# Transformer block with differential and top-k sparse attention, Strassen-style MLP

A Trainium2 kernel in Tile, and a series of changes to it. Each change is traced through the code, then its result is given.

The kernel runs a 1024-token block: projections, differential attention, index-scored top-k sparse attention, an output projection and a squared-ReLU MLP. Matrix operands are split into a high and a low part, and the three products in `PASSES` are accumulated in PSUM. The second half is a list of calls queued through `do` with a planned time each; the eight token blocks, the Strassen-style up products `P1` to `P7` and the down products are interleaved in it. Pools are opened and closed as the phases change, for example `my`, which gives way to `mp2` and `up` in `open_up`, and `up`, which gives way to `dn` in `close_up`. Semaphores and slot waits are generated from tile accesses; what the code itself fixes is the order of the calls and the number of slots per tag.

## The inputs

The reference program's inputs, by name, type and shape:

~~~text
x: float32 [1, 1024, 1024]
w_in: float32 [1, 1024, 3656]
w_out: float32 [1, 1024, 1024]
w_up: float32 [1, 1024, 4096]
w_down: float32 [1, 4096, 1024]
g_pre_mix: float32 [1, 1024]
g_post_mix: float32 [1, 1024]
g_pre_mlp: float32 [1, 1024]
g_post_mlp: float32 [1, 1024]
g_diff_sub: float32 [1, 128]
lambda_q1: float32 [1, 64]
lambda_k1: float32 [1, 64]
lambda_q2: float32 [1, 64]
lambda_k2: float32 [1, 64]
~~~

## The kernel

This version passes the check below. Parts that the changes do not touch are left out, as marked.

~~~python
import math
from contextlib import ExitStack
from itertools import chain, cycle, repeat
import numpy as np
import concourse.bass as bass
import concourse.tile as tile
from concourse import mybir
from concourse.masks import make_identity
F32 = mybir.dt.float32
F32R = mybir.dt.float32r
BF16 = mybir.dt.bfloat16
I32 = mybir.dt.int32
AF = mybir.ActivationFunctionType
ALU = mybir.AluOpType
AX = mybir.AxisListType
PSUM = bass.MemoryType.PSUM
DRAM = bass.MemoryType.DRAM
P = 128
D = 1024
S = 1024
NB = S // P
KT = D // P
FF = 4096
HD = 64
NH = 8
NDH = 4
TOPK = 256
EPS = 1e-6
NEGBIG = -3.3e38
MASK = 2.0 ** 100
IDX_SCALE = (8 ** -0.5) * (64 ** -0.5)
LAM_INIT = 0.8 - 0.6 * math.exp(-0.3 * 0)
INV_FREQ = np.array(
# ... lines 34 to 38 left out
def bcast_rows(ap, n):
    return bass.AP(tensor=ap.tensor, offset=ap.offset, ap=[[0, P], [1, n]])
def hybrid_block(ctx, tc, a):
    nc = tc.nc
    V, A, G, T = nc.vector, nc.scalar, nc.gpsimd, nc.tensor
    ld = nc.sync
    dram = ctx.enter_context(tc.tile_pool(name="dram", bufs=1, space=DRAM))
    cst = ctx.enter_context(tc.tile_pool(name="cst", bufs=1, side="left"))
    wp = ctx.enter_context(tc.tile_pool(name="wp", bufs=3, side="left"))
    sm = ctx.enter_context(tc.tile_pool(name="sm", bufs=6, side="left"))
    ps = ctx.enter_context(tc.tile_pool(name="ps", bufs=1, space=PSUM))
    hs = ExitStack()
    hp = hs.enter_context(tc.tile_pool(name="hp", bufs=8, side="left"))
    ats = ExitStack()
    scp = ats.enter_context(tc.tile_pool(name="scp", bufs=1, side="right"))
    at = ats.enter_context(tc.tile_pool(name="at", bufs=1, side="right"))
    p1s = ExitStack()
    p1 = p1s.enter_context(tc.tile_pool(name="p1", bufs=1, side="right"))
    def psS(name):
        return ps.tile([P, 2, 512], F32, tag="s", bufs=2, name=name)
    def psM(name):
        return ps.tile([P, 512], F32, tag="mm", bufs=4, name=name)
    def scratch(name, shape):
        return dram.tile(shape, F32, name=name)
# ... lines 63 to 74 left out
    ident = cst.tile([P, P], F32, name="ident")
    make_identity(nc, ident)
    mhalf = cst.tile([P, 1], F32, name="mhalf")
    V.memset(mhalf, -0.5)
    gt = lambda name: wp.tile([P, D], F32, tag="g", bufs=1, name=name)
    def rstd_of(ss, n, r=None):
        m = sm.tile([P, 1], F32, name="rs_m")
        G.tensor_scalar(m, ss, 1.0 / n, EPS, op0=ALU.mult, op1=ALU.add)
        if r is None:
            r = sm.tile([P, 1], F32, name="rs_r")
        G.tensor_tensor(r, m, mhalf, op=ALU.pow)
        return r
    def hi_act(o, i):
        A.activation(o, i, AF.Copy)
    def cp(eng, o, i):
        if eng is A:
            A.activation(o, i, AF.Copy)
        elif eng is V:
            V.tensor_copy(o, i)
        else:
            G.tensor_scalar(o, i, 1.0, 1.0, op0=ALU.mult, op1=ALU.mult)
    hi_eng = chain([A, A], repeat(G))
    lo_eng = cycle([G, G, V])
    rope_eng = cycle([G, G, A])
    diff_eng = cycle([A, V])
    def hi_next(o, i):
        cp(next(hi_eng), o, i)
    def split_w(src, dst_hi, dst_lo, hi, lo_eng=V):
        st = wp.tile([P, D], F32, tag="wst", bufs=2, name="wst")
        ld.dma_start(st, src)
        hi(dst_hi, st)
        for c in range(0, D, 512):
            lo_eng.tensor_sub(dst_lo[:, c:c + 512], st[:, c:c + 512], dst_hi[:, c:c + 512].bitcast(F32))
    def load_w(src, hi, tag="whl", bufs=3, pool=None, lo_eng=V):
        w = (pool or wp).tile([P, 2, D], F32R, tag=tag, bufs=bufs, name="w_" + tag)
        split_w(src, w[:, 0, :], w[:, 1, :], hi, lo_eng)
        return w
    hT = [[hp.tile([P, 2, S], F32R, tag="big", name=f"hT{g}{p}") for p in range(2)] for g in range(4)]
    g_preT = cst.tile([P, KT], F32, name="g_preT")
    r_pre = cst.tile([P, NB], F32, name="r_pre")
    ones = at.tile([P, S], F32, tag="vt", bufs=3, name="ones")[:, :P]
    V.memset(ones, 1.0)
    cosT = p1.tile([P, S], F32, name="cosT")
    sinT = p1.tile([P, S], F32, name="sinT")
    def hTs(part, kt, t0, t1):
        return hT[kt // 2][part][:, kt % 2, t0:t1]
    PASSES = ((0, 0), (0, 1), (1, 0))
# ... lines 122 to 131 left out
    def rope_mm(name):
        return p1.tile([P, 2, 512], F32, tag="rope", bufs=2, name=name)
    def rope_hl(name):
        return p1.tile([P, 2, 512], F32R, tag="hl", bufs=2, name=name)
# ... lines 136 to 141 left out
            def load(i, grp=grp, box=box):
                box.setdefault("w", []).append(load_w(a["wq"][tile0 + 2 * grp + i], hi_next, lo_eng=next(lo_eng)))
            def mul(o, p, t):
                if scale is None:
                    V.tensor_mul(o, p, t)
                else:
                    V.scalar_tensor_tensor(o, p, scale, t, op0=ALU.mult, op1=ALU.mult)
# ... lines 149 to 177 left out
    def v_split(vt, pv, tb):
        r = r_pre[:, tb:tb + 1]
        A.activation(vt[:, :, 0, :], pv, AF.Copy, scale=r)
        V.scalar_tensor_tensor(vt[:, :, 1, :], pv, r, vt[:, :, 0, :].bitcast(F32), op0=ALU.mult, op1=ALU.subtract)
    def v_pieces(chunk0, heads, dst, chunks=(0, 1)):
# ... lines 183 to 185 left out
        for c in chunks:
# ... lines 187 to 189 left out
            def load(i, c=c, box=box):
                box.setdefault("w", []).append(load_w(a["wv"][chunk0 + c, i], hi_next, lo_eng=next(lo_eng)))
            def piece(q, c=c, box=box):
# ... lines 193 to 203 left out
                vt = p1.tile([P, 2 * nh, 2, dv], F32R, tag="hl", bufs=2, name="vt")
# ... lines 205 to 215 left out
        def __init__(self, pieces):
            self.p = pieces
            self.n = 0
            self.run = None
            self.loaded = set()
        def preload(self):
            self._load(2)
        def left(self):
            return sum(1 for k, _ in self.p[self.n:] if k == "mm")
        def _load(self, upto):
            for j in range(min(upto, len(self.p))):
                if self.p[j][0] == "load" and j not in self.loaded:
                    self.loaded.add(j)
                    self.p[j][1]()
# ... lines 230 to 243 left out
        def step(self):
            while self.part():
                pass
# ... lines 247 to 251 left out
    NK = HD + 8
    NV = 256 + NK
# ... lines 254 to 263 left out
    for kt in range(KT):
        if kt % 3 == 0:
            grp[kt // 3] = wp.tile([P, 2, D], F32R, tag="whl", bufs=3, name="wv0")
            wst = at.tile([P, D], F32, tag="kst", bufs=3, name="wst0")
        w = grp[kt // 3][:, :, (kt % 3) * NV:(kt % 3 + 1) * NV]
        ws = wst[:, (kt % 3) * NV:(kt % 3 + 1) * NV]
        xs = at.tile([P, S], F32, tag=("P", "pt")[kt % 2], bufs=3, name="xs")
# ... lines 271 to 290 left out
    csk = at.tile([P, NB, 2, HD], F32, tag="vt", bufs=3, name="csk")
    widx = cst.tile([P, NB, 8], F32, name="widx")
    mk_ = rope_mm("mmk").rearrange("p a (b c) -> p a b c", c=HD)
    def x_row(tb):
        xt = at.tile([P, D], F32, tag=("P", "pt")[tb % 2], bufs=3, name="xt")
# ... lines 296 to 298 left out
        junk = at.tile([P, D], BF16, tag="jk", bufs=1, name="junk")
        ss = sm.tile([P, 1], F32, name="ss")
        A.activation(junk, xt, AF.Square, accum_out=ss)
        rstd_of(ss, D, r_pre[:, tb:tb + 1])
    def v0_end(q):
        vt = p1.tile([P, 2, 2, 2, P], F32R, tag="hl", bufs=2, name="vt")
# ... lines 305 to 325 left out
    def r_half(t0):
        p = psM("pr")
        for j in range(4):
            rb = at.tile([P, P], F32, tag="ot", bufs=2, name="rb")
# ... lines 330 to 351 left out
    wsgn = cst.tile([P, NB, 8], F32, name="wsgn")
    wabs = cst.tile([P, NB, 8], F32, name="wabs")
    A.activation(wsgn, widx, AF.Sign)
    A.activation(wabs, widx, AF.Abs)
    tri = scp.tile([P, S], BF16, name="tri")
# ... lines 357 to 359 left out
    def seg(n):
        n = max(n, 256)
        return [(0, n)] if n <= 512 else [(0, n // 2), (n // 2, n)]
    def s_view(s, n):
        return s[:, 0, :n] if n <= 512 else s[:, :, :n // 2]
    def f_view(t, n):
        return t[:, :n] if n <= 512 else t[:, :n].rearrange("p (a b) -> p a b", a=2)
    for _ in range(10):
        dense.step()
    KI = []
    for part in range(2):
        t = at.tile([P, S], F32R, tag="kst", bufs=3, name=f"KI{part}")
# ... lines 372 to 374 left out
    TBS = ((3, 5, 6), (2, 4, 7))
    score = {}
    def idx_unit(i, ist, hook=None):
        n = (i + 1) * P
        Q = at.tile([P, NH, P], F32R, tag="pt", bufs=3, name="QI")
        ld.dma_start(Q.bitcast(F32), q_i_d[:, :, i * P:(i + 1) * P].rearrange("h c t -> c h t"))
        sc = scp.tile([P, n], F32, name=f"score{i}")
        score[i] = sc
        for h in range(NH):
# ... lines 384 to 387 left out
            r = at.tile([P, S], F32, tag="P", bufs=3, name="rl")
# ... lines 389 to 401 left out
    NT = len(TBS[0])
    ON_DVE = (0,)
    nvec, vbits = [], []
    for gr in range(2):
        nv = cst.tile([P, NT], F32, name=f"nvec{gr}")
# ... lines 407 to 409 left out
        vbits.append(cst.tile([P, NT], I32, name=f"vbits{gr}"))
    cnt = lambda name: sm.tile([P, NT], F32, tag="cnt", bufs=4, name=name)
    junk_b = lambda: at.tile([P, S], BF16, tag="jk", bufs=1, name="jk")
    junk_d = lambda: at.tile([P, 512], BF16, tag="jkd", bufs=1, name="jkd")
    def count_dve(gr, op, thr):
        c = cnt("cn")
        for j, i in enumerate(TBS[gr]):
            n = (i + 1) * P
            V.tensor_scalar(junk_b()[:, :n], score[i], thr if isinstance(thr, float) else thr[:, j:j + 1], None,
                            op0=op, op1=ALU.add, accum_out=c[:, j:j + 1])
        return c
    def topk_start(gr):
        c = count_dve(gr, ALU.is_ge, 0.0)
        V.tensor_scalar(vbits[gr], c, TOPK - 0.5, -1.0, op0=ALU.is_lt, op1=ALU.mult)
    def topk_round(gr, b):
        v = vbits[gr]
        t = sm.tile([P, NT], I32, tag="tb", bufs=3, name="tbits")
# ... lines 427 to 436 left out
        m = sm.tile([P, NT], I32, tag="mi", bufs=2, name="mi")
        V.tensor_tensor(m, f, nvec[gr], op=ALU.is_le)
        V.scalar_tensor_tensor(v, m, b, v, op0=ALU.logical_shift_left, op1=ALU.bitwise_xor)
    def topk_end(gr):
        v = vbits[gr]
        d = sm.tile([P, NT], I32, tag="dd", bufs=2, name="dd")
        V.tensor_scalar(d, v, 0.0, -2.0, op0=ALU.is_lt, op1=ALU.mult)
        V.tensor_scalar(d, d, 1.0, None, op0=ALU.add)
        c2 = sm.tile([P, NT], I32, tag="c2", bufs=2, name="c2")
# ... lines 446 to 450 left out
    def topk_mask1(gr, j):
# ... lines 452 to 454 left out
        se = at.tile([P, 2, S], BF16, tag="pt", bufs=3, name="te")
        s_, e_ = se[:, 0, :n], se[:, 1, :n]
        u_ = at.tile([P, S], F32, tag="pt", bufs=3, name="tu")[:, :n]
# ... lines 458 to 464 left out
    def topk_mask2(gr, j):
        i = TBS[gr][j]
        n = (i + 1) * P
        s_, e_, u_, f = mk[i]
        V.tensor_scalar(s_, s_, 0.0, MASK, op0=ALU.is_ge, op1=ALU.mult)
        V.scalar_tensor_tensor(u_, u_, f[:, 2:3], e_, op0=ALU.is_le, op1=ALU.mult)
        V.scalar_tensor_tensor(score[i], u_, -MASK, s_, op0=ALU.mult, op1=ALU.add)
    def seq(gr):
        r = [lambda: topk_start(gr)]
        r += [lambda b=b: topk_round(gr, b) for b in range(30, -1, -1)]
        r.append(lambda: topk_end(gr))
        for j in range(NT):
            r += [lambda j=j: topk_mask1(gr, j), lambda j=j: topk_mask2(gr, j)]
        return r
    seqs = [seq(0), seq(1)]
    nh_ = [0]
    def hook(inst):
        nh_[0] += 1
        if nh_[0] % 6 == 1:
            with tc.issue_after(inst.ins):
                seqs[0].pop(0)()
# ... lines 486 to 498 left out
    lam4 = cst.tile([P, 4, HD], F32, name="lam4")
    for j, nm in enumerate(("lambda_q1", "lambda_k1", "lambda_q2", "lambda_k2")):
        ld.dma_start(lam4[:, j, :], bcast_rows(a[nm], HD))
    ls = cst.tile([P, 4], F32, name="ls")
# ... lines 503 to 506 left out
    neglam = cst.tile([P, 1], F32, name="neglam")
    V.tensor_sub(neglam, ls[:, 3:4], ls[:, 2:3])
    V.tensor_scalar(neglam, neglam, -LAM_INIT, None, op0=ALU.add)
    g_sub = cst.tile([P, P], F32, name="g_sub")
# ... lines 511 to 521 left out
    def one_p():
        np_[0] += 1
        if np_[0] % 4 == 0:
            return gt("pg")
        return at.tile([P, S], F32, tag="P", bufs=3, name="p1")
    def two_p(wide):
        if wide:
            t = wp.tile([P, 2, S], F32, tag="whl", bufs=3, name="p2")
            return [t[:, 0, :], t[:, 1, :]]
        return [one_p() for m in range(2)]
    diff_kv = {}
    anchor = []
    def diff_load(h):
        ks = []
        for m in range(2):
            k = at.tile([P, S], F32R, tag="kst", bufs=3, name="Kd")
# ... lines 538 to 540 left out
        for b in range(2):
            t = at.tile([P, 4, 2 * P], F32R, tag="vt", bufs=3, name="Vd")
# ... lines 543 to 545 left out
    def diff_A(h, i, box):
# ... lines 547 to 550 left out
        Q = at.tile([P, 4, P], F32R, tag="qd", bufs=3, name="Qd")
# ... lines 552 to 554 left out
        st = sm.tile([P, 8], F32, tag="st", bufs=4, name="st")
# ... lines 556 to 564 left out
    def flush(n):
        while len(pvq) > n:
            pvq.pop(0)()
    def diff_groups(h, i, box):
        p, st, v = box["p"], box["st"], box["v"]
        for k0 in range(0, i + 1, 4):
# ... lines 571 to 575 left out
            hl = at.tile([P, 2, 512], F32R, tag="pt", bufs=3, name="pthl")
# ... lines 577 to 590 left out
    def diff_end(h, i, o, st):
        ot = at.tile([P, 2, P], F32, tag="ot", bufs=2, name="ot")
        A.activation(ot[:, 0, :], o[:, P:2 * P], AF.Copy, scale=st[:, 4:5])
        V.scalar_tensor_tensor(ot[:, 1, :], o[:, :P], st[:, 4:5], ot[:, 0, :], op0=ALU.mult, op1=ALU.add)
        ss = sm.tile([P, 1], F32, name="ssd")
# ... lines 596 to 603 left out
    def run_steps(share):
        nonlocal done_steps
        while done_steps < min(len(steps), share ** 0.9 * len(steps)):
            with tc.issue_after(anchor[-3].ins):
                steps[done_steps]()
            done_steps += 1
    LAG = 2
    LEAD = 2
# ... lines 612 to 634 left out
    p2 = p2s.enter_context(tc.tile_pool(name="p2", bufs=1, side="right"))
    mixA = [hp.tile([P, 2, 4, 2 * P], F32R, tag="big", name=f"mixA{g}") for g in range(4)]
    wo = {}
    def load_wo(half):
        wo[half] = [[hp.tile([P, 2, D], F32R, tag="big", name=f"wo{half}{p}{g}") for g in range(2)] for p in range(2)]
        for ct in range(4):
            split_w(a["wo"][half * 4 + ct], wo[half][0][ct // 2][:, ct % 2, :], wo[half][1][ct // 2][:, ct % 2, :], hi_act, (V, (V, G)[ct % 2])[half])
    dsa_kv = {}
    def dsa_load(h):
        k = at.tile([P, S], F32R, tag="kst", bufs=3, name="Ka")
        ld.dma_start(k.bitcast(F32), k_a_d[h])
        v = at.tile([P, NB, P], F32R, tag="vt", bufs=3, name="Va")
        ld.dma_start(v.bitcast(F32), v_a_d[h].rearrange("b p c -> p b c"))
        dsa_kv[h] = k, v
    def dsa_A(h, g, wide, box):
# ... lines 650 to 652 left out
        Q = at.tile([P, 2, 2 * P], F32R, tag="qd", bufs=3, name="Qa")
        src = q_a_d[h, :, 2 * g * P:(2 * g + 2) * P].rearrange("(l d) t -> d l t", l=2)
        for j in range(2):
            ld.dma_start(Q[j * 64:(j + 1) * 64].bitcast(F32), src)
        pp = two_p(wide)
        box.update(pp=pp, v=v)
        for q in range(2):
            i = 2 * g + q
            n = (i + 1) * P
            st = sm.tile([P, 4], F32, tag="st2", bufs=6, name="st2")
# ... lines 663 to 669 left out
    def dsa_groups(h, g, box):
        pp, v = box["pp"], box["v"]
        for g2 in range(g + 1):
# ... lines 673 to 675 left out
            hl = pool.tile([P, 2, 512], F32R, tag="pt", bufs=2 if pool is p2 else 3, name="ptahl")
# ... lines 677 to 701 left out
    def dsa_end(h, g, o):
        ot = at.tile([P, 256], F32, tag="ot", bufs=2, name="ota")
# ... lines 704 to 709 left out
    def outB_load(tb):
        m = p2.tile([P, 512], F32, tag="mb", bufs=2, name="mb")
# ... lines 712 to 715 left out
        hl = p2.tile([P, 2, 512], F32R, tag="mbhl", bufs=2, name="mbhl")
# ... lines 717 to 721 left out
    LEAD = 3
    LAG = 3
    ng = 0
    def outB_all():
        hl = outB_load(0)
        for tb in range(NB):
            for ch in range(2):
# ... lines 729 to 737 left out
                yt = p2.tile([P, 512], F32, tag="yt", bufs=2, name="yt")
                A.activation(yt, p, AF.Copy)
                ld.dma_start(yb_d[tb * P:(tb + 1) * P, ch * 512:(ch + 1) * 512], yt)
                yield
# ... lines 742 to 745 left out
    filler = outB_all()
    total = sum(2 * (2 * g + 1) * 2 + (g + 1) * 8 for _, g in units)
    due = 0.0
    def fill(c):
        nonlocal due
        if ng < 1:
            return
        due += c / total * 192 / 0.88
        while due >= 1:
            due -= 1
            if next(filler, "end") == "end":
                due = -1e9
    def sc_step(gen, nn, q):
        if next(gen, "end") != "end":
            fill(2 * (2 * units[nn][1] + q + 0.5))
    for n in range(len(units) + LEAD):
# ... lines 762 to 787 left out
    def do(t, fn, *args):
        todo.append((t, len(todo), fn, args))
    MM = 0.229
    ms = ExitStack()
    mp = ms.enter_context(tc.tile_pool(name="mp", bufs=1, side="right"))
    sp = ms.enter_context(tc.tile_pool(name="sp", bufs=1, side="right"))
    mys = ExitStack()
    my = mys.enter_context(tc.tile_pool(name="my", bufs=1, side="right"))
    late = {}
    BUFS = {"mp": 5, "hp": 8, "mp2": 4, "dn": 1}
    pool_of = lambda k: {"mp": mp, "hp": hp, **late}[k]
    def big(k, shape, name, dt=F32R):
        return pool_of(k).tile(shape, dt, tag="big", bufs=BUFS[k], name=name)
    H = {}
    def h_tiles(name, k):
        H[name] = [big(k, [P, 4, 512], f"H{name}{p}") for p in range(2)]
    h_tiles("B11", "mp")
    h_tiles("B21", "mp")
    H["B22"] = [mp.tile([P, 4, 512], F32R, tag="ul", bufs=1, name="HB220"), big("mp", [P, 4, 512], "HB221")]
    NP = FF // P // 2
    NCH = NP // 2
    nr = [0]
    def raw(src):
        nr[0] += 1
        pool, bufs = (wp, 2) if nr[0] % 3 else (sp, 1)
        t = pool.tile([P, D], F32, tag="wst", bufs=bufs, name="wst")
        ld.dma_start(t, src)
        return t
    def hi_of(w, src):
        A.activation(w[:, 0], src, AF.Copy)
    def lo_of(w, src):
        V.tensor_sub(w[:, 1], src, w[:, 0].bitcast(F32))
    def split_at(th, tl, box, k, make, src):
        def f():
            box[k] = make()
            hi_of(box[k], src())
        do(th, f)
        do(tl, lambda: lo_of(box[k], src()))
    wbox = [{} for _ in range(NP)]
    whl = lambda: wp.tile([P, 2, D], F32R, tag="whl", bufs=3, name="w_up")
    def up_weights(p, t):
        b = wbox[p]
        do(t["ra"], lambda: b.update(ra=raw(a["wu"][2 * p])))
        do(t["rb"], lambda: b.update(rb=raw(a["wu"][2 * p + 1])))
        def s_tile():
            if p == 0:
                b["s"] = my.tile([P, 4, 512], F32, tag="su", bufs=1, name="su0")
            else:
                b["s"] = big("hp", [P, 4, 512], "su", F32)
        s = lambda i: b["s"][:, i, :]
        ra = lambda i: b["ra"][:, i * 512:(i + 1) * 512]
        rb = lambda i: b["rb"][:, i * 512:(i + 1) * 512]
        do(t["s"], s_tile)
        do(t["s"], lambda: V.tensor_add(s(2), rb(0), rb(1)))
        do(t["s"] + 0.01, lambda: V.tensor_sub(s(1), ra(0), rb(0)))
        do(t["s"] + 0.02, lambda: V.tensor_sub(s(0), s(2), ra(0)))
        do(t.get("s4", t["s"] + 0.03), lambda: V.tensor_sub(s(3), ra(1), s(0)))
        split_at(*t["w1"], b, "w1", whl, lambda: b["ra"])
        split_at(*t["w2"], b, "w2", whl, lambda: b["s"][:, 0:2, :].rearrange("p a b -> p (a b)"))
        split_at(*t["w3"], b, "w3", whl, lambda: b["s"][:, 2:4, :].rearrange("p a b -> p (a b)"))
        split_at(*t["w4"], b, "w4", lambda: wp.tile([P, 2, 512], F32R, tag="g", bufs=1, name="w_a22"), lambda: rb(1))
    WHERE = {"A11": ("w1", 0), "A12": ("w1", 1), "S2": ("w2", 0), "S3": ("w2", 1),
             "S1": ("w3", 0), "S4": ("w3", 1), "A22": ("w4", 0)}
    def up_mm(o, p, l, h, first, last):
        k, i = WHERE[l]
        w = wbox[p][k][:, :, i * 512:(i + 1) * 512].rearrange("p l (k c) -> p l k c", k=4)
        for kt in range(4):
            for j, (pw, ph) in enumerate(PASSES):
                T.matmul(o, w[:, pw, kt, :], H[h][ph][:, kt, :], start=(first and kt == 0 and j == 0),
                         stop=(last and kt == 3 and j == 2), skip_group_check=True)
    g_post = gt("g_post")
    g_mlp = my.tile([P, D], F32, tag="g_mlp", bufs=1, name="g_mlp")
    ld.dma_start(g_post, bcast_rows(a["g_post_mix"], D))
    do(-1.5, lambda: ld.dma_start(g_mlp, bcast_rows(a["g_pre_mlp"], D)))
    junk = lambda name: my.tile([P, D], BF16, tag="r", bufs=1, name=name)
    M = 7.6
    E = 7 * M + 24 * MM
# ... lines 865 to 867 left out
    def block(pos, i):
# ... lines 869 to 871 left out
        def load_y():
            if pos < 2:
                if pos == 0:
                    y01.append(wp.tile([P, 2, D], F32, tag="whl", bufs=3, name="y01"))
                b["y"] = y01[0][:, pos, :]
            else:
                b["y"] = my.tile([P, D], F32, tag="y", bufs=4, name="y")
            ld.dma_start(b["y"], yb_d[row, :])
            b["ss"] = sm.tile([P, 2], F32, name="ss2")
        def load_x():
            b["x"] = my.tile([P, D], F32, tag="x", bufs=2, name="xt2")
            ld.dma_start(b["x"], a["x"][row, :])
# ... lines 884 to 890 left out
        cs = lambda ch: slice(ch * 512, (ch + 1) * 512)
        def add(ch):
            V.tensor_add(b["y"][:, cs(ch)], b["p", ch], b["y"][:, cs(ch)])
        def square(ch):
            A.activation(junk("jk3")[:, :512], b["y"][:, cs(ch)], AF.Square, accum_out=b["ss"][:, ch:ch + 1])
        def rs1():
            sq = sm.tile([P, 1], F32, name="sq2")
            G.tensor_add(sq, b["ss"][:, 0:1], b["ss"][:, 1:2])
            b["r1"] = rstd_of(sq, D)
        def rs2():
            b["r2"] = rstd_of(b["ss3"], D)
        def square2():
            b["ss3"] = sm.tile([P, 1], F32, name="ss3")
            A.activation(junk("jk4"), b["x"], AF.Square, accum_out=b["ss3"])
        def add_x():
            V.tensor_add(b["x"], b["x"], b["y"])
            ld.dma_start(x1_d[row, :], b["x"])
        def tr(ks):
            for k in ks:
                b["t", k] = psM("tr")
                for j in range(4):
                    T.transpose(b["t", k][:, j * P:(j + 1) * P], b["y"][:, k * 512 + j * P:k * 512 + (j + 1) * P], ident)
        fin = pos > NB - 4
        do(t - 3 if pos > 1 else -9 + 0.1 * pos, load_y)
        do(t + 1 if pos else -2, load_x)
        for ch in range(2):
            do(t + ch * 2.8, mm, ch)
            do((t + 3.5, t + 5.6)[ch], add, ch)
            do((t + 4.2, t + 6.3)[ch], square, ch)
        do(t + 7.2, rs1)
# ... lines 921 to 924 left out
        def normed(c):
            V.scalar_tensor_tensor(b["y"][:, c], b["x"][:, c], b["r2"], g_mlp[:, c], op0=ALU.mult, op1=ALU.mult)
        tt = t + (15.2 if fin else 20.7)
        if pos < NB - 1:
            do(t + 13.8, normed, slice(0, D))
            do(tt, tr, (0, 1))
        else:
            for k in range(2):
                do(t + 13.8 + 0.65 * k, normed, cs(k))
                do(tt - 0.6 + 0.6 * k, tr, (k,))
        cols = slice(q * P, (q + 1) * P)
        ps4 = lambda k: b["t", k].rearrange("p (k t) -> p k t", k=4)
        e = tt + 1
        def keep():
            bb[q] = my.tile([P, 2, 512], F32, tag="bb", bufs=2, name="bb")
        def t_tile():
            t4[q] = big("hp", [P, 4, 512], f"t4{q}", F32)
        if half == 0:
            do(e, keep)
            for k, nm in enumerate(("B11", "B21")):
                do(e + 0.1 + 1.2 * k, lambda k=k, nm=nm: A.activation(H[nm][0][:, :, cols], ps4(k), AF.Copy))
                do(e + 0.2 + 1.2 * k, lambda k=k: A.activation(bb[q][:, k, :], b["t", k], AF.Copy))
                do(e + (1.0, 4.0)[k], lambda k=k, nm=nm: V.tensor_sub(H[nm][1][:, :, cols], ps4(k), H[nm][0][:, :, cols].bitcast(F32)))
        else:
            T1, T2, T3, T4 = (lambda j=j: t4[q][:, j, :] for j in range(4))
            end = pos == NB - 1
            do(e, t_tile)
            do(e + (0.1 if fin else 0.9), lambda: V.tensor_sub(T1(), b["t", 0], bb[q][:, 0, :]))
            do(e + (0.7 if fin else 1.0), lambda: V.tensor_sub(T2(), b["t", 1], T1()))
            do(e + (1.9 if end else 0.8), lambda: A.activation(H["B22"][0][:, :, cols], ps4(1), AF.Copy))
            do(e + (2.0 if fin else 4.0), lambda: V.tensor_sub(T3(), T2(), bb[q][:, 0, :]))
            do(e + (3.3 if end else (2.6 if fin else 4.1)), lambda: V.tensor_sub(T4(), bb[q][:, 1, :], T2()))
            do(e + (6.8 if end else (3.2 if fin else 4.2)), lambda: V.tensor_sub(H["B22"][1][:, :, cols], ps4(1), H["B22"][0][:, :, cols].bitcast(F32)))
    for pos, i in enumerate((0, 1, 2, 3, 6, 4, 5, 7)):
        block(pos, i)
    def t_split(nm, q, th, tl):
        j = int(nm[1]) - 1
        cols = slice(q * P, (q + 1) * P)
        v = lambda: t4[q][:, j, :].rearrange("p (k t) -> p k t", k=4)
        do(th, lambda: A.activation(H[nm][0][:, :, cols], v(), AF.Copy))
        do(tl, lambda: V.tensor_sub(H[nm][1][:, :, cols], v(), H[nm][0][:, :, cols].bitcast(F32)))
    do(E + 0.1, h_tiles, "T2", "hp")
    do(E + 0.1, h_tiles, "T3", "hp")
    for q in range(3):
        t_split("T2", q, (E + 0.15, E + 0.75, E + 5.2)[q], (E + 0.8, E + 1.4, E + 5.8)[q])
        t_split("T3", q, E + 5.7 + 0.6 * q, (E + 6.4, E + 7.0, E + 9.2)[q])
    t_split("T2", 3, E + 11.55, E + 12.1)
    t_split("T3", 3, E + 12.9, E + 13.4)
    prods = [(0, "P1"), (1, "P1"), (0, "P2"), (1, "P2")]
    start = {pk: E + 0.05 + 12 * MM * i for i, pk in enumerate(prods)}
    U0 = E + 13.0
    t = U0
    for p in range(NP):
        for k in ("P1", "P6", "P7", "P5", "P2", "P4", "P3"):
            if (p, k) not in start:
                start[p, k] = t
                t += 12 * MM
    D0 = t
    end = {k: v + 12 * MM for k, v in start.items()}
    OPEN = E + 14.3
    ups = ExitStack()
    def open_up():
        mys.close()
        late["mp2"] = ms.enter_context(tc.tile_pool(name="mp2", bufs=1, side="right"))
        late["up"] = ups.enter_context(tc.tile_pool(name="up", bufs=1, side="right"))
        h_tiles("T1", "mp2")
        h_tiles("T4", "mp2")
    do(OPEN, open_up)
    for q in range(4):
        t_split("T1", q, OPEN + 0.3 + 0.6 * q, OPEN + 0.8 + 0.6 * q)
        t_split("T4", q, OPEN + 3.7 + 0.6 * q, OPEN + 4.4 + 0.6 * q)
    ubox = [{} for _ in range(NP)]
    def relu2(d, s):
        A.activation(d, s, AF.Relu)
        A.activation(d, d, AF.Square)
    def mlp_up(p):
        b = ubox[p]
        plain = p // 2 == NCH - 1
        evt = lambda nm: late["up"].tile([P, 512], F32, tag=nm, bufs=1, name=nm)
        def prod(k, o, l, h, first, last):
            do(start[p, k], lambda: up_mm(b[o], p, l, h, first, last))
        def ab():
            ab_ = psS("pab")
            b["a"], b["b"] = ab_[:, 0, :], ab_[:, 1, :]
        def c():
            b["c"] = psM("pc")
        def d():
            b["d"] = psM("pd")
        do(start[p, "P1"], ab)
        prod("P1", "a", "A11", "B11", True, False)
        prod("P6", "b", "S2", "T2", True, True)
        do(start[p, "P7"], c)
        prod("P7", "c", "S3", "T3", True, False)
        do(start[p, "P5"], d)
        prod("P5", "d", "S1", "T1", True, False)
        prod("P2", "a", "A12", "B21", False, True)
        prod("P3", "d", "S4", "B22", False, True)
        prod("P4", "c", "A22", "T4", False, True)
        def u1():
            b["u1"] = late["up"].tile([P, 2, 512], F32, tag="u1", bufs=1, name="u1")
        def u2():
            b["u2"] = late["up"].tile([P, 2, 512], F32, tag="u2", bufs=1, name="u2")
        a11, a12 = (lambda i=i: b["u1"][:, i, :] for i in range(2))
        a22, a21 = (lambda i=i: b["u2"][:, i, :] for i in range(2))
        def e1():
            b["e1"] = sp.tile([P, 512], F32, tag="e1", bufs=2, name="e1")
            A.activation(b["e1"], b["a"], AF.Copy)
        def e2():
            b["e2"] = evt("e2")
            V.tensor_add(b["e2"], b["b"], b["e1"])
        def e3():
            b["e3"] = evt("e3")
            V.tensor_add(b["e3"], b["c"], b["e2"])
        do(end[p, "P1"] + 0.01, e1)
        do(end[p, "P6"] + 0.02, e2)
        do(end[p, "P7"] + 0.02, e3)
        do(end[p, "P5"], u2)
        do(end[p, "P5"] + 0.02, lambda: V.tensor_add(a22(), b["d"], b["e3"]))
        do(end[p, "P5"] + 0.7, lambda: relu2(a22(), a22()))
        t11 = max(end[p, "P2"] + 1.05, OPEN + 6.2 if p == 0 else end[p - 1, "P3"] + 3.5)
        do(t11, u1)
        do(t11 + 0.01, lambda: relu2(a11(), b["a"]))
        do(end[p, "P3"] + 0.02, lambda: V.tensor_add(a21(), b["d"], b["e2"]))
        final = p == NP - 1
        do(end[p, "P3"] + (2.9 if final else 1.2), lambda: relu2(a21(), a21()))
        do(end[p, "P4"] + 0.02, lambda: V.tensor_add(a12(), b["c"], b["e2"]))
        do(end[p, "P4"] + (4.2 if final else 0.65), lambda: relu2(a12(), a12()))
        z = end[p, "P3"]
        def store(src, g, th, tl):
            def hi():
                n = src().shape[1]
                b["st", g] = big("hp", [P, 4, n, 2, P], "stg")
                A.activation(b["st", g][:, :, :, 0, :], src().rearrange("p c (q t) -> p q c t", q=4), AF.Copy)
            def lo():
                st, n = b["st", g], src().shape[1]
                V.tensor_sub(st[:, :, :, 1, :], src().rearrange("p c (q t) -> p q c t", q=4), st[:, :, :, 0, :].bitcast(F32))
                for q in range(4):
                    ld.dma_start(u_d[p // 2, q, :, p % 2, g:g + n], st[:, q].bitcast(F32))
            do(th, hi)
            do(tl, lo)
        s = lambda i: b["sd"][:, i, :]
        if plain:
            store(lambda: b["u1"], 0, z + (3.0 if final else -0.85), z + (4.6 if final else 0.6))
            store(lambda: b["u2"], 2, z + (3.6 if final else 2.3), z + (4.9 if final else 3.4))
        else:
            store(lambda: b["u1"], 0, z - 0.85, z + 0.6)
            store(lambda: b["u2"][:, 0:1, :], 6, z - 3.0, z - 2.1)
            def sd():
                b["sd"] = big("hp", [P, 4, 512], "sd", F32)
                V.tensor_add(s(0), a21(), a22())
            do(z + 2.9, sd)
            do(z + 3.0, lambda: V.tensor_sub(s(1), s(0), a11()))
            do(z + 3.1, lambda: V.tensor_sub(s(2), a11(), a21()))
            do(z + 3.2, lambda: V.tensor_sub(s(3), a12(), s(1)))
            store(lambda: b["sd"][:, 0:2, :], 2, z + 4.2, z + 5.3)
            store(lambda: b["sd"][:, 2:4, :], 4, z + 5.3, z + 6.5)
    for p in range(NP):
        mlp_up(p)
    t0 = lambda p: start[p, "P1"]
    up_weights(0, {"ra": -4, "rb": -3.9, "s": 11.9, "w1": (12.0, 15.2), "w2": (15.3, 18.8),
                   "w3": (end[0, "P2"] + 0.1, E + 13.8), "w4": (E + 4.5, E + 16.6)})
    up_weights(1, {"ra": 2, "rb": 24.0, "w1": (4 * M + 4.9, 4 * M + 7), "s": U0 + 7.6, "w2": (U0 + 9.5, U0 + 10.3),
                   "w3": (U0 + 10.8, U0 + 11.6), "w4": (U0 + 13.8, U0 + 14.4)})
    up_weights(2, {"ra": U0 - 5, "rb": U0 + 9, "s": U0 + 17.0, "w1": (U0 + 16.8, U0 + 18.4), "w2": (U0 + 19.3, U0 + 20.5),
                   "w3": (U0 + 24.8, U0 + 26), "w4": (U0 + 27.6, U0 + 28.5)})
    for p in range(3, NP):
        b = t0(p - 1)
        up_weights(p, {"ra": b - 11, "rb": b - 3, "s": b + 8.9, "s4": b + 11.7, "w2": (b + 10.8, b + 12.2), "w1": (b + 13.76, b + 14.8),
                       "w3": (b + 19.3, b + 21.0), "w4": (b + 26.3, b + 27.6) if p < NP - 1 else (b + 21.6, b + 22.2)})
    UN = 42 * MM
    dbase = lambda c: D0 + 4 * UN * c
    yq, yu = [], []
    def close_up():
        ups.close()
        late["dn"] = ms.enter_context(tc.tile_pool(name="dn", bufs=1, side="right"))
    do(D0 + 5.5, close_up)
    def y_tiles():
        yu.append(big("mp2", [P, 4, 512], "yu", F32))
        for q in range(4):
            yq.append(big("mp" if q == 3 else "mp2", [P, 4, 512], f"yq{q}", F32))
    do(D0 + 0.5, y_tiles)
    LEFT = {"A11": 0, "A12": 1, "S1": 2, "S2": 3, "S3": 4, "S4": 5, "A22": 6}
    rbox = [[{}, {}] for _ in range(NCH)]
    PLACE = {"y": ("hp", "hp"), "x": ("hp", "hp"), "z": ("mp", "mp")}, {"y": ("hp", "hp"), "x": ("dn", "mp"), "z": ("hp", "hp")}
    half = lambda w, i: w[:, :, i * 512:(i + 1) * 512]
    def down_weights(c, times):
        for j in range(2):
            b, tm = rbox[c][j], times[j]
            f = 4 * c + 2 * j
            def both(b=b, f=f):
                t = big("hp", [P, 2, D], "wst2", F32)
                for i, nm in enumerate(("ra", "rb")):
                    b[nm] = t[:, i, :]
                    ld.dma_start(b[nm], a["wd"][f + i])
            if "r" in tm:
                do(tm["r"], both)
            else:
                do(tm["ra"], lambda b=b, f=f: b.update(ra=raw(a["wd"][f])))
                do(tm["rb"], lambda b=b, f=f: b.update(rb=raw(a["wd"][f + 1])))
            def b11(j=j, b=b):
                if j == 0:
                    rbox[c][0]["b11"] = big("mp", [P, 2, 2, 512], "wd_b")
                b["b"] = rbox[c][0]["b11"][:, j]
                hi_of(b["b"], b["ra"][:, :512])
            do(tm["b"][0], b11)
            do(tm["b"][1], lambda b=b: lo_of(b["b"], b["ra"][:, :512]))
            lo_, hi_ = slice(0, 512), slice(512, D)
            def t13(b=b):
                V.tensor_sub(b["ra"][:, lo_], b["ra"][:, hi_], b["ra"][:, lo_])
                V.tensor_sub(b["ra"][:, hi_], b["rb"][:, hi_], b["ra"][:, hi_])
            def t24(b=b):
                V.tensor_sub(b["rb"][:, hi_], b["rb"][:, hi_], b["ra"][:, lo_])
                V.tensor_sub(b["rb"][:, lo_], b["rb"][:, lo_], b["rb"][:, hi_])
            mk = lambda k, j=j: (lambda: big(PLACE[c % 2][k][j], [P, 2, D], "wd_" + k))
            split_at(*tm["x"], b, "wx", mk("x"), lambda b=b: b["rb"])
            do(tm["t13"], t13)
            do(tm["t24"], t24)
            split_at(*tm["y"], b, "wy", mk("y"), lambda b=b: b["ra"])
            split_at(*tm["z"], b, "wz", mk("z"), lambda b=b: b["rb"])
    def right_of(c, j, r):
        b = rbox[c][j]
        if r == "B11":
            return b["b"]
        k, i = {"T1": ("wy", 0), "T3": ("wy", 1), "B21": ("wx", 0), "B22": ("wx", 1), "T4": ("wz", 0), "T2": ("wz", 1)}[r]
        return half(b[k], i)
    nu = [0]
    def down_left(box, c, q, n):
        box["l"] = []
        for j in range(2):
            nu[0] += 1
            pool, tag, bufs = (wp, "whl", 3) if nu[0] % 4 else (mp, "ul", 1)
            t = pool.tile([P, n, 2, P], F32R, tag=tag, bufs=bufs, name="ul")
            ld.dma_start(t.bitcast(F32), u_d[c, q, :, j, :n])
            box["l"].append(t)
    def down_mm(o, left, l, right, first, last):
        for j in range(2):
            for i, (pl, pr) in enumerate(PASSES):
                T.matmul(o, left[j][:, l, pl, :], right[j][:, pr, :],
                         start=(first and j == 0 and i == 0), stop=(last and j == 1 and i == 2), skip_group_check=True)
    t15 = t0(NP - 1)
    def left_time(n):
        if n == 0:
            return t15 + 13.8
        if n == 1:
            return t15 + 16.6
        return D0 + UN * (n - 1) + 0.05
    def unit(c, q):
# ... lines 1172 to 1174 left out
        def banks():
            ab = psS("qab")
            b.update(a=ab[:, 0, :], b=ab[:, 1, :], c=psM("qc"), d=psM("qd"))
# ... lines 1178 to 1180 left out
        def mm(k, o, l, r, first, last):
            do(t + 6 * MM * k, lambda: down_mm(b[o], b["l"], LEFT[l], [right_of(c, j, r) for j in range(2)], first, last))
        def add(k, y, o, new=True):
            def f():
                if c == 0 and new:
                    A.activation(y(), b[o], AF.Copy)
                else:
                    V.tensor_add(y(), b[o], y())
# ... lines 1189 to 1195 left out
        mm(3, "a", "A12", "B21", False, True)
        add(3, y1, "a")
        mm(4, "b", "S2", "T2", True, True)
        add(4, y2, "b", False)
        mm(5, "c", "A22", "T4", False, True)
        add(5, y3, "c")
        mm(6, "d", "S4", "B22", False, True)
        add(6, y5, "d")
        if c == NCH - 2:
            do(t + UN + 1.5, lambda: V.tensor_add(yq[q][:, 1:4, :], yq[q][:, 1:4, :], y2()[:, None, :].to_broadcast([P, 3, 512])))
    for c in range(NCH - 1):
        for q in range(4):
            unit(c, q)
    def shift(b, t):
        return {k: tuple(b + x for x in v) if isinstance(v, tuple) else b + v for k, v in t.items()}
    down_weights(0, [
        shift(t15, {"ra": -11, "rb": -3, "b": (3.0, 4.0), "t13": 4.4, "y": (5.6, 6.6), "x": (9.0, 10.5), "t24": 12.9, "z": (14.1, 17.3)}),
        shift(t15, {"r": -10, "b": (3.5, 4.1), "t13": 6.0, "y": (8.0, 9.4), "x": (10.1, 11.7), "t24": 14.0, "z": (15.3, 20.6)})])
    for c in range(1, NCH - 1):
        t1 = {"ra": -2.4, "rb": 10.8, "b": (14, 14.7), "t13": 15.4, "y": (17, 18)}
        if c % 2:
            t1.update(x=(30.4, 31.4), t24=32.6, z=(33.8, 34.8))
        else:
            t1.update(x=(19.5, 20.5), t24=21.8, z=(30.4, 31.4))
        down_weights(c, [
            shift(dbase(c - 1), {"ra": -24.5 if c > 1 else -11, "rb": -4.2 if c == 1 else (-15 if c % 2 else -4.2), "b": (3, 3.7), "t13": 4.4, "x": (5.6, 6.6),
                                 "t24": 7.8, "y": (9, 10), "z": (11.5, 12.5)}),
            shift(dbase(c - 1), t1)])
    b = dbase(NCH - 2)
    last = [[{}, {}], [{}, {}]]
# ... lines 1226 to 1232 left out
    def load_gf():
        gf["g"] = gt("g_fin")
        ld.dma_start(gf["g"], bcast_rows(a["g_post_mlp"], D))
    do(D0 + 9, load_gf)
    L0 = dbase(NCH - 1)
    SUM = 12 * MM
    def last_unit(q):
        t, b = L0 + 4 * SUM * q, {}
        do(L0 - UN + 0.05 if q == 0 else (L0 + 0.05 if q == 1 else t - 4 * SUM + 0.05), down_left, b, NCH - 1, q, 4)
        def banks():
            ab = psS("qab")
            b["o"] = ab[:, 0, :], psM("qc"), ab[:, 1, :], psM("qd")
        do(t, banks)
        for hb, (l1, l2) in enumerate(((0, 1), (3, 2))):
            row = slice((2 * q + hb) * P, (2 * q + hb + 1) * P)
            x = {}
            y = lambda hb=hb: yq[q][:, 2 * hb:2 * hb + 2, :]
            def load(x=x, row=row):
                x["x"] = wp.tile([P, D], F32, tag="wst", bufs=2, name="x1t")
                ld.dma_start(x["x"], x1_d[row, :])
                x["ss"] = sm.tile([P, 2], F32, name="ss4")
            tb = t + 2 * SUM * hb
            do(tb - 1.9, load)
            for ch in range(2):
                tc_ = tb + SUM * ch
                def mm(ch=ch, hb=hb, l1=l1, l2=l2):
                    o = b["o"][2 * hb + ch]
                    right = lambda i: [last[j][i]["w"][:, :, ch * 512:(ch + 1) * 512] for j in range(2)]
                    down_mm(o, b["l"], l1, right(0), True, False)
                    down_mm(o, b["l"], l2, right(1), False, True)
                do(tc_, mm)
                e = tc_ + SUM
                do(e + 0.02, lambda ch=ch, hb=hb, y=y: V.tensor_add(y()[:, ch, :], b["o"][2 * hb + ch], y()[:, ch, :]))
                def sq(ch=ch, x=x, y=y):
                    jk = sp.tile([P, 512], F32, tag="e1", bufs=2, name="jk5")
                    A.activation(jk, y()[:, ch, :], AF.Square, accum_out=x["ss"][:, ch:ch + 1])
                do(e + 0.7, sq)
                do(e + 1.5, lambda ch=ch, y=y: V.tensor_mul(y()[:, ch, :], y()[:, ch, :], gf["g"][:, ch * 512:(ch + 1) * 512]))
            def rs(x=x):
                x["r"] = sm.tile([P, 1], F32, name="rs_r")
                G.tensor_scalar(x["m"][:, 1:2], x["ss"][:, 1:2], 1.0 / D, x["m"][:, 0:1], op0=ALU.mult, op1=ALU.add)
                G.tensor_tensor(x["r"], x["m"][:, 1:2], mhalf, op=ALU.pow)
            def rs0(x=x):
                x["m"] = sm.tile([P, 2], F32, name="rs_2")
                G.tensor_scalar(x["m"][:, 0:1], x["ss"][:, 0:1], 1.0 / D, EPS, op0=ALU.mult, op1=ALU.add)
            do(e - SUM + 1.6, rs0)
            do(e + 1.6, rs)
            def out(ch, x=x, y=y, row=row):
                cs = slice(ch * 512, (ch + 1) * 512)
                V.scalar_tensor_tensor(y()[:, ch, :], y()[:, ch, :], x["r"], x["x"][:, cs], op0=ALU.mult, op1=ALU.add)
                ld.dma_start(a["out"][row, cs], y()[:, ch, :])
            do(e + 2.77, out, 0)
            do(e + 2.78, out, 1)
# ... lines 1286 to 1292 left out
def _layouts(inp):
# ... lines 1294 to 1309 left out
    tab = lambda fn: np.ascontiguousarray(np.tile(fn(ang.astype(np.float64)).astype(np.float32).T, (4, 1)))
# ... lines 1311 to 1330 left out
def build(arrays):
    import concourse.bacc as bacc
    nc = bacc.Bacc("TRN2", target_bir_lowering=False, num_devices=1)
    aps = {k: nc.dram_tensor(f"in_{k}", v.shape, F32, kind="ExternalInput").ap() for k, v in arrays.items()}
    aps["out"] = nc.dram_tensor("out_0", (S, D), F32, kind="ExternalOutput").ap()
# ... lines 1336 to 1338 left out
def kernel(**inputs):
    from concourse.bass_utils import run_bass_kernel_spmd
    arrays = _layouts(inputs)
    nc = build(arrays)
    r = run_bass_kernel_spmd(nc, [{f"in_{k}": v for k, v in arrays.items()}], core_ids=[0])
    return r.results[0]["out_0"].reshape(1, S, D)
~~~

## The check

Each version is built for the chip and then run in the instruction-level simulator with its race detector on. The run must end, and the outputs must be finite and agree with the reference within bounds. A version can fail by a data race (a PSUM bank conflict among them), a semaphore race, a deadlock, NaN or inf, wrong values, a read of memory that it has not written, or a refusal by the build. The simulator fills memory that was never written with NaN and refuses most reads of bytes that still belong to an earlier tile. Tile gives a tile its slot at its first write; tiles of one tag take their slots in the order in which the code first writes them, while other ready work may be reordered; a deadlock over slots is found when the kernel is built.

## Change 1, to the kernel above

~~~diff
--- before.py
+++ after.py
@@ -1082,7 +1082,7 @@
         mlp_up(p)
     t0 = lambda p: start[p, "P1"]
     up_weights(0, {"ra": -4, "rb": -3.9, "s": 11.9, "w1": (12.0, 15.2), "w2": (15.3, 18.8),
-                   "w3": (end[0, "P2"] + 0.1, E + 13.8), "w4": (E + 4.5, E + 16.6)})
+                   "w3": (end[0, "P2"] + 0.1, E + 15.4), "w4": (E + 4.5, E + 16.6)})
     up_weights(1, {"ra": 2, "rb": 24.0, "w1": (4 * M + 4.9, 4 * M + 7), "s": U0 + 7.6, "w2": (U0 + 9.5, U0 + 10.3),
                    "w3": (U0 + 10.8, U0 + 11.6), "w4": (U0 + 13.8, U0 + 14.4)})
     up_weights(2, {"ra": U0 - 5, "rb": U0 + 9, "s": U0 + 17.0, "w1": (U0 + 16.8, U0 + 18.4), "w2": (U0 + 19.3, U0 + 20.5),
~~~

The change moves the low-part subtraction of `w3` for the first weight pair from `E + 13.8` to `E + 15.4`. Two things are to be checked: whether the `su` tile in `my` that the subtraction reads is still allocated when it is issued, and whether both halves of `w3` are written before the `P5` and `P3` products of that pair read them.

Pair 0's `b["s"]` is `su0`, a tile of `my`. `open_up`, at `OPEN = E + 14.3`, runs `mys.close()` and opens `mp2` and `up` on the same side, in the space `my` gives up. That space passes on once every `my` tile has had its last reader, and `su0` is now read at `E + 15.4`, after the close.

Between them stands the first `T1` split: its copy on A at `OPEN + 0.3` writes an `mp2` tile, its subtraction on V comes at `OPEN + 0.8`, which is `E + 15.1`. `tc.manual_schedule` holds V to the order in which the calls are written, and VectorE is strict FIFO (the Trainium skill, "TensorE: Matmul & The Clock Gate"). The `w3` subtraction waits behind that of `T1`, which waits for A's copy, which waits for the space, which waits for the `w3` subtraction.

Pair 0's `w4` subtraction at `E + 16.6` is stuck behind them, so its `rb` keeps one of two `wst` slots in `wp`. Pair 1's `rb` keeps the other, and pair 2's `ra` gets none. The second place is in order: `P5` at E + 18.5 and `P3` at E + 24.0 follow both halves of `w3`.

Verdict: it deadlocks.

Result: the version deadlocked.

~~~text
DeadlockException: Deadlock detected!
Tile wst_8833 (needed by I-8834, InstDMACopy from kernel.py::814) is waiting for a slot of tag 'wst' (without tag= or offset=, a tile's tag is its name) of pool 'wp' (bufs=2); all of that tag's slots are held by wst_8209, wst_8405.
If the tiles on a line above must be live at the same time, raise bufs= for their tag or give some of them another tag.
  line 1342, in kernel: nc = build(arrays)
  line 1336, in build: with tile.TileContext(nc, schedule_with_timeline_sim=True) as tc, ExitStack() as ctx:
~~~

## Change 2, to the kernel above

This one passes the check and is taken as given; a later change starts from it.

~~~diff
--- before.py
+++ after.py
@@ -99,8 +99,8 @@
     diff_eng = cycle([A, V])
     def hi_next(o, i):
         cp(next(hi_eng), o, i)
-    def split_w(src, dst_hi, dst_lo, hi, lo_eng=V):
-        st = wp.tile([P, D], F32, tag="wst", bufs=2, name="wst")
+    def split_w(src, dst_hi, dst_lo, hi, lo_eng=V, pool=wp, tag="wst"):
+        st = pool.tile([P, D], F32, tag=tag, bufs=2, name="wst")
         ld.dma_start(st, src)
         hi(dst_hi, st)
         for c in range(0, D, 512):
@@ -638,7 +638,8 @@
     def load_wo(half):
         wo[half] = [[hp.tile([P, 2, D], F32R, tag="big", name=f"wo{half}{p}{g}") for g in range(2)] for p in range(2)]
         for ct in range(4):
-            split_w(a["wo"][half * 4 + ct], wo[half][0][ct // 2][:, ct % 2, :], wo[half][1][ct // 2][:, ct % 2, :], hi_act, (V, (V, G)[ct % 2])[half])
+            raw_in = {} if half or ct < 2 else dict(pool=p2, tag="mbhl")
+            split_w(a["wo"][half * 4 + ct], wo[half][0][ct // 2][:, ct % 2, :], wo[half][1][ct // 2][:, ct % 2, :], hi_act, (V, (V, G)[ct % 2])[half], **raw_in)
     dsa_kv = {}
     def dsa_load(h):
         k = at.tile([P, S], F32R, tag="kst", bufs=3, name="Ka")
@@ -750,7 +751,7 @@
         nonlocal due
         if ng < 1:
             return
-        due += c / total * 192 / 0.88
+        due += c / total * 192
         while due >= 1:
             due -= 1
             if next(filler, "end") == "end":
@@ -905,8 +906,8 @@
         def add_x():
             V.tensor_add(b["x"], b["x"], b["y"])
             ld.dma_start(x1_d[row, :], b["x"])
-        def tr(ks):
-            for k in ks:
+        def tr():
+            for k in range(2):
                 b["t", k] = psM("tr")
                 for j in range(4):
                     T.transpose(b["t", k][:, j * P:(j + 1) * P], b["y"][:, k * 512 + j * P:k * 512 + (j + 1) * P], ident)
@@ -922,16 +923,9 @@
         do(t + 9.9, add_x)
         do(t + 11.1, square2)
         do(t + 12.4, rs2)
-        def normed(c):
-            V.scalar_tensor_tensor(b["y"][:, c], b["x"][:, c], b["r2"], g_mlp[:, c], op0=ALU.mult, op1=ALU.mult)
+        do(t + 13.8, lambda: V.scalar_tensor_tensor(b["y"], b["x"], b["r2"], g_mlp, op0=ALU.mult, op1=ALU.mult))
         tt = t + (15.2 if fin else 20.7)
-        if pos < NB - 1:
-            do(t + 13.8, normed, slice(0, D))
-            do(tt, tr, (0, 1))
-        else:
-            for k in range(2):
-                do(t + 13.8 + 0.65 * k, normed, cs(k))
-                do(tt - 0.6 + 0.6 * k, tr, (k,))
+        do(tt, tr)
         cols = slice(q * P, (q + 1) * P)
         ps4 = lambda k: b["t", k].rearrange("p (k t) -> p k t", k=4)
         e = tt + 1
~~~

## Change 3, on top of change 2

~~~diff
--- before.py
+++ after.py
@@ -638,8 +638,7 @@
     def load_wo(half):
         wo[half] = [[hp.tile([P, 2, D], F32R, tag="big", name=f"wo{half}{p}{g}") for g in range(2)] for p in range(2)]
         for ct in range(4):
-            raw_in = {} if half or ct < 2 else dict(pool=p2, tag="mbhl")
-            split_w(a["wo"][half * 4 + ct], wo[half][0][ct // 2][:, ct % 2, :], wo[half][1][ct // 2][:, ct % 2, :], hi_act, (V, (V, G)[ct % 2])[half], **raw_in)
+            split_w(a["wo"][half * 4 + ct], wo[half][0][ct // 2][:, ct % 2, :], wo[half][1][ct // 2][:, ct % 2, :], hi_act, (V, (V, G)[ct % 2])[half])
     dsa_kv = {}
     def dsa_load(h):
         k = at.tile([P, S], F32R, tag="kst", bufs=3, name="Ka")
@@ -945,7 +944,7 @@
             do(e, t_tile)
             do(e + (0.1 if fin else 0.9), lambda: V.tensor_sub(T1(), b["t", 0], bb[q][:, 0, :]))
             do(e + (0.7 if fin else 1.0), lambda: V.tensor_sub(T2(), b["t", 1], T1()))
-            do(e + (1.9 if end else 0.8), lambda: A.activation(H["B22"][0][:, :, cols], ps4(1), AF.Copy))
+            do(e + 0.8, lambda: A.activation(H["B22"][0][:, :, cols], ps4(1), AF.Copy))
             do(e + (2.0 if fin else 4.0), lambda: V.tensor_sub(T3(), T2(), bb[q][:, 0, :]))
             do(e + (3.3 if end else (2.6 if fin else 4.1)), lambda: V.tensor_sub(T4(), bb[q][:, 1, :], T2()))
             do(e + (6.8 if end else (3.2 if fin else 4.2)), lambda: V.tensor_sub(H["B22"][1][:, :, cols], ps4(1), H["B22"][0][:, :, cols].bitcast(F32)))
@@ -1035,14 +1034,13 @@
         do(end[p, "P5"], u2)
         do(end[p, "P5"] + 0.02, lambda: V.tensor_add(a22(), b["d"], b["e3"]))
         do(end[p, "P5"] + 0.7, lambda: relu2(a22(), a22()))
-        t11 = max(end[p, "P2"] + 1.05, OPEN + 6.2 if p == 0 else end[p - 1, "P3"] + 3.5)
+        t11 = max(end[p, "P2"] + 1.05, OPEN + 0.1 if p == 0 else end[p - 1, "P3"] + 3.5)
         do(t11, u1)
         do(t11 + 0.01, lambda: relu2(a11(), b["a"]))
         do(end[p, "P3"] + 0.02, lambda: V.tensor_add(a21(), b["d"], b["e2"]))
-        final = p == NP - 1
-        do(end[p, "P3"] + (2.9 if final else 1.2), lambda: relu2(a21(), a21()))
+        do(end[p, "P3"] + 1.2, lambda: relu2(a21(), a21()))
         do(end[p, "P4"] + 0.02, lambda: V.tensor_add(a12(), b["c"], b["e2"]))
-        do(end[p, "P4"] + (4.2 if final else 0.65), lambda: relu2(a12(), a12()))
+        do(end[p, "P4"] + 0.65, lambda: relu2(a12(), a12()))
         z = end[p, "P3"]
         def store(src, g, th, tl):
             def hi():
@@ -1058,8 +1056,8 @@
             do(tl, lo)
         s = lambda i: b["sd"][:, i, :]
         if plain:
-            store(lambda: b["u1"], 0, z + (3.0 if final else -0.85), z + (4.6 if final else 0.6))
-            store(lambda: b["u2"], 2, z + (3.6 if final else 2.3), z + (4.9 if final else 3.4))
+            store(lambda: b["u1"], 0, z - 0.85, z + 0.6)
+            store(lambda: b["u2"], 2, z + 2.3, z + 3.4)
         else:
             store(lambda: b["u1"], 0, z - 0.85, z + 0.6)
             store(lambda: b["u2"][:, 0:1, :], 6, z - 3.0, z - 2.1)
@@ -1076,10 +1074,10 @@
         mlp_up(p)
     t0 = lambda p: start[p, "P1"]
     up_weights(0, {"ra": -4, "rb": -3.9, "s": 11.9, "w1": (12.0, 15.2), "w2": (15.3, 18.8),
-                   "w3": (end[0, "P2"] + 0.1, E + 13.8), "w4": (E + 4.5, E + 16.6)})
+                   "w3": (end[0, "P2"] + 0.1, end[0, "P2"] + 0.9), "w4": (E + 4.5, E + 9.8)})
     up_weights(1, {"ra": 2, "rb": 24.0, "w1": (4 * M + 4.9, 4 * M + 7), "s": U0 + 7.6, "w2": (U0 + 9.5, U0 + 10.3),
                    "w3": (U0 + 10.8, U0 + 11.6), "w4": (U0 + 13.8, U0 + 14.4)})
-    up_weights(2, {"ra": U0 - 5, "rb": U0 + 9, "s": U0 + 17.0, "w1": (U0 + 16.8, U0 + 18.4), "w2": (U0 + 19.3, U0 + 20.5),
+    up_weights(2, {"ra": U0 - 5, "rb": U0 + 9, "s": U0 + 16.5, "w1": (U0 + 17.5, U0 + 18.4), "w2": (U0 + 19.3, U0 + 20.5),
                    "w3": (U0 + 24.8, U0 + 26), "w4": (U0 + 27.6, U0 + 28.5)})
     for p in range(3, NP):
         b = t0(p - 1)
@@ -1091,7 +1089,7 @@
     def close_up():
         ups.close()
         late["dn"] = ms.enter_context(tc.tile_pool(name="dn", bufs=1, side="right"))
-    do(D0 + 5.5, close_up)
+    do(D0 + 3.5, close_up)
     def y_tiles():
         yu.append(big("mp2", [P, 4, 512], "yu", F32))
         for q in range(4):
@@ -1203,8 +1201,8 @@
     def shift(b, t):
         return {k: tuple(b + x for x in v) if isinstance(v, tuple) else b + v for k, v in t.items()}
     down_weights(0, [
-        shift(t15, {"ra": -11, "rb": -3, "b": (3.0, 4.0), "t13": 4.4, "y": (5.6, 6.6), "x": (9.0, 10.5), "t24": 12.9, "z": (14.1, 17.3)}),
-        shift(t15, {"r": -10, "b": (3.5, 4.1), "t13": 6.0, "y": (8.0, 9.4), "x": (10.1, 11.7), "t24": 14.0, "z": (15.3, 20.6)})])
+        shift(t15, {"ra": -11, "rb": -3, "b": (3.0, 4.0), "t13": 4.4, "y": (5.6, 6.6), "x": (9.0, 10.5), "t24": 12.9, "z": (14.1, 15.3)}),
+        shift(t15, {"r": -10, "b": (3.5, 4.1), "t13": 6.0, "y": (8.0, 9.4), "x": (10.1, 11.7), "t24": 14.0, "z": (15.3, 16.3)})])
     for c in range(1, NCH - 1):
         t1 = {"ra": -2.4, "rb": 10.8, "b": (14, 14.7), "t13": 15.4, "y": (17, 18)}
         if c % 2:
@@ -1235,7 +1233,7 @@
         do(L0 - UN + 0.05 if q == 0 else (L0 + 0.05 if q == 1 else t - 4 * SUM + 0.05), down_left, b, NCH - 1, q, 4)
         def banks():
             ab = psS("qab")
-            b["o"] = ab[:, 0, :], psM("qc"), ab[:, 1, :], psM("qd")
+            b["o"] = ab[:, 0, :], ab[:, 1, :], psM("qc"), psM("qd")
         do(t, banks)
         for hb, (l1, l2) in enumerate(((0, 1), (3, 2))):
             row = slice((2 * q + hb) * P, (2 * q + hb + 1) * P)
@@ -1263,13 +1261,9 @@
                 do(e + 0.7, sq)
                 do(e + 1.5, lambda ch=ch, y=y: V.tensor_mul(y()[:, ch, :], y()[:, ch, :], gf["g"][:, ch * 512:(ch + 1) * 512]))
             def rs(x=x):
-                x["r"] = sm.tile([P, 1], F32, name="rs_r")
-                G.tensor_scalar(x["m"][:, 1:2], x["ss"][:, 1:2], 1.0 / D, x["m"][:, 0:1], op0=ALU.mult, op1=ALU.add)
-                G.tensor_tensor(x["r"], x["m"][:, 1:2], mhalf, op=ALU.pow)
-            def rs0(x=x):
-                x["m"] = sm.tile([P, 2], F32, name="rs_2")
-                G.tensor_scalar(x["m"][:, 0:1], x["ss"][:, 0:1], 1.0 / D, EPS, op0=ALU.mult, op1=ALU.add)
-            do(e - SUM + 1.6, rs0)
+                s = sm.tile([P, 1], F32, name="sq")
+                G.tensor_add(s, x["ss"][:, 0:1], x["ss"][:, 1:2])
+                x["r"] = rstd_of(s, D)
             do(e + 1.6, rs)
             def out(ch, x=x, y=y, row=row):
                 cs = slice(ch * 512, (ch + 1) * 512)
~~~

The change returns `load_wo` to `wst`, drops the final pair's special times, retimes several weight splits, closes `up` earlier, and simplifies `last_unit`. Two things are to be checked: whether every access to `u1` and `u2` precedes `close_up` and each `store` follows its `relu2`, and whether the `big` slots of `hp` can be granted with `s` of `up_weights(2)` written ahead of `sd`.

For the last pair `P3` ends at `D0`, so `z` is `D0`, and `P4` ends 2.748 earlier. The `relu2` calls fall at D0 - 4.436 for `a11`, D0 - 2.098 for `a12`, D0 - 7.544 for `a22` and D0 + 1.2 for `a21`. The store of `u1` reads at D0 - 0.85 and D0 + 0.6, that of `u2` at D0 + 2.3 and D0 + 3.4; their DMAs read the `stg` tile in `hp`. `close_up` at `D0 + 3.5` follows the last access, and every store follows its `relu2`.

Of the 8 `big` slots in `hp`, `T2` and `T3` keep 4. The four `t4` tiles are last read by U0 + 7.5, which leaves 4. Pair 1's `su` is last read at U0 + 11.6, and pair 0's first two `stg` tiles at U0 + 11.64 and U0 + 14.34, plus their DMAs. Then come `su` of pair 2 at U0 + 16.5, `sd` at U0 + 16.64 and two `stg` at U0 + 17.94 and U0 + 19.04: four tiles for four slots. The first write of that `su`, `V.tensor_add(s(2), rb(0), rb(1))`, needs only loaded weights, so `sd` waits on nothing behind itself.

Verdict: it passes the check.

Result: the version passed the check.

## Change 4, on top of change 3

~~~diff
--- before.py
+++ after.py
@@ -99,8 +99,8 @@
     diff_eng = cycle([A, V])
     def hi_next(o, i):
         cp(next(hi_eng), o, i)
-    def split_w(src, dst_hi, dst_lo, hi, lo_eng=V, pool=wp, tag="wst"):
-        st = pool.tile([P, D], F32, tag=tag, bufs=2, name="wst")
+    def split_w(src, dst_hi, dst_lo, hi, lo_eng=V):
+        st = wp.tile([P, D], F32, tag="wst", bufs=2, name="wst")
         ld.dma_start(st, src)
         hi(dst_hi, st)
         for c in range(0, D, 512):
@@ -1038,10 +1038,10 @@
         do(t11, u1)
         do(t11 + 0.01, lambda: relu2(a11(), b["a"]))
         do(end[p, "P3"] + 0.02, lambda: V.tensor_add(a21(), b["d"], b["e2"]))
-        do(end[p, "P3"] + 1.2, lambda: relu2(a21(), a21()))
-        do(end[p, "P4"] + 0.02, lambda: V.tensor_add(a12(), b["c"], b["e2"]))
-        do(end[p, "P4"] + 0.65, lambda: relu2(a12(), a12()))
-        z = end[p, "P3"]
+        do(end[p, "P3"] + 0.7, lambda: relu2(a21(), a21()))
+        z = end[p, "P4"]
+        do(z + 0.02, lambda: V.tensor_add(a12(), b["c"], b["e2"]))
+        do(z + 0.65, lambda: relu2(a12(), a12()))
         def store(src, g, th, tl):
             def hi():
                 n = src().shape[1]
@@ -1056,33 +1056,33 @@
             do(tl, lo)
         s = lambda i: b["sd"][:, i, :]
         if plain:
-            store(lambda: b["u1"], 0, z - 0.85, z + 0.6)
-            store(lambda: b["u2"], 2, z + 2.3, z + 3.4)
+            store(lambda: b["u2"], 2, z - 0.4, z + 0.7)
+            store(lambda: b["u1"], 0, z + 2.0, z + 3.0)
         else:
-            store(lambda: b["u1"], 0, z - 0.85, z + 0.6)
-            store(lambda: b["u2"][:, 0:1, :], 6, z - 3.0, z - 2.1)
+            store(lambda: b["u2"][:, 0:1, :], 6, z - 0.5, z - 0.1)
             def sd():
                 b["sd"] = big("hp", [P, 4, 512], "sd", F32)
-                V.tensor_add(s(0), a21(), a22())
-            do(z + 2.9, sd)
-            do(z + 3.0, lambda: V.tensor_sub(s(1), s(0), a11()))
-            do(z + 3.1, lambda: V.tensor_sub(s(2), a11(), a21()))
-            do(z + 3.2, lambda: V.tensor_sub(s(3), a12(), s(1)))
-            store(lambda: b["sd"][:, 0:2, :], 2, z + 4.2, z + 5.3)
-            store(lambda: b["sd"][:, 2:4, :], 4, z + 5.3, z + 6.5)
+                V.tensor_sub(s(2), a11(), a21())
+            do(z - 0.05, sd)
+            do(z + 0.1, lambda: V.tensor_add(s(0), a21(), a22()))
+            do(z + 0.15, lambda: V.tensor_sub(s(1), s(0), a11()))
+            do(z + 2.0, lambda: V.tensor_sub(s(3), a12(), s(1)))
+            store(lambda: b["u1"], 0, z + 2.05, z + 3.0)
+            store(lambda: b["sd"][:, 0:2, :], 2, z + 3.1, z + 4.2)
+            store(lambda: b["sd"][:, 2:4, :], 4, z + 3.2, z + 6.0)
     for p in range(NP):
         mlp_up(p)
     t0 = lambda p: start[p, "P1"]
-    up_weights(0, {"ra": -4, "rb": -3.9, "s": 11.9, "w1": (12.0, 15.2), "w2": (15.3, 18.8),
+    up_weights(0, {"ra": -9.5, "rb": -9.4, "s": 0.0, "w1": (0.3, 0.5), "w2": (1.1, 6.9),
                    "w3": (end[0, "P2"] + 0.1, end[0, "P2"] + 0.9), "w4": (E + 4.5, E + 9.8)})
-    up_weights(1, {"ra": 2, "rb": 24.0, "w1": (4 * M + 4.9, 4 * M + 7), "s": U0 + 7.6, "w2": (U0 + 9.5, U0 + 10.3),
-                   "w3": (U0 + 10.8, U0 + 11.6), "w4": (U0 + 13.8, U0 + 14.4)})
+    up_weights(1, {"ra": -9.3, "rb": 10.0, "w1": (2 * M + 4.2, 2 * M + 5.0), "s": U0 + 3.6, "w2": (U0 + 5.7, U0 + 7.0),
+                   "w3": (U0 + 7.6, U0 + 9.5), "w4": (U0 + 13.8, U0 + 14.4)})
     up_weights(2, {"ra": U0 - 5, "rb": U0 + 9, "s": U0 + 16.5, "w1": (U0 + 17.5, U0 + 18.4), "w2": (U0 + 19.3, U0 + 20.5),
                    "w3": (U0 + 24.8, U0 + 26), "w4": (U0 + 27.6, U0 + 28.5)})
     for p in range(3, NP):
         b = t0(p - 1)
         up_weights(p, {"ra": b - 11, "rb": b - 3, "s": b + 8.9, "s4": b + 11.7, "w2": (b + 10.8, b + 12.2), "w1": (b + 13.76, b + 14.8),
-                       "w3": (b + 19.3, b + 21.0), "w4": (b + 26.3, b + 27.6) if p < NP - 1 else (b + 21.6, b + 22.2)})
+                       "w3": (b + 16.55, b + 17.6), "w4": (b + 24.9, b + 26.7)})
     UN = 42 * MM
     dbase = lambda c: D0 + 4 * UN * c
     yq, yu = [], []
~~~

The change removes the unused `split_w` parameters, rebases the stores in `mlp_up` on the end of `P4`, and moves early weight loads and splits forward. Two things are to be checked: whether `a21` is added and passed through `relu2` before `store` and `sd` read it, and whether `w1` of `up_weights(1)` can get a `whl` slot without waiting on work behind it, given `y01`.

`z` is now `end[p, "P4"]`, and `P3` ends 2.748 after it. `a21` is added at z + 2.768 and passed through `relu2` at z + 3.448, yet `sd` reads it at `z - 0.05` and the plain store of `u2` at `z - 0.4`. That reads an unwritten half, a fault that a run would show. The build meets the other place first.

`whl` has 3 slots. `y01` takes one, pair 0's `w1` at 0.3 and `w2` at 1.1 the others, kept for products from `E` = 58.7 on. Pair 1's `w1` is copied on A at 19.4 and subtracted on V at 20.2, so only `y01` can give way. With blocks `M` = 7.6 apart, its last reader is block 1's `tr` at 28.3, fed by the normalization on V at 21.4.

`tc.manual_schedule` holds V to the order in which the calls are written, and VectorE is strict FIFO (the Trainium skill, "TensorE: Matmul & The Clock Gate"). The copy waits for `y01`, `y01` for `tr`, `tr` for the normalization, which stands behind the subtraction, which waits for the copy. The normalization also holds block 1's `x`, so block 3 finds both `x` slots taken.

Verdict: it deadlocks.

Result: the version deadlocked.

~~~text
DeadlockException: Deadlock detected!
Tile xt2_8408 (needed by I-8409, InstDMACopy from kernel.py::883) is waiting for a slot of tag 'x' of pool 'my' (bufs=2); all of that tag's slots are held by xt2_8279, xt2_8335.
Tile w_up_8358 (needed by I-8359, InstActivation from kernel.py::817) is waiting for a slot of tag 'whl' of pool 'wp' (bufs=3); all of that tag's slots are held by w_up_8234, w_up_8237, y01_8208.
Tile ya_8412 (needed by I-8413, InstMatmult from kernel.py::888) is waiting for a slot of tag 'mm' of pool 'ps' (bufs=4); all of that tag's slots are held by tr_8368, tr_8373, ya_8339, ya_8392.
If the tiles on a line above must be live at the same time, raise bufs= for their tag or give some of them another tag.
  line 1330, in kernel: nc = build(arrays)
[cut]
~~~
